# A change to a kernel

A Trainium2 kernel in raw Bass. Each change is traced through the code before it is run; then its result is given, and at the end why.

## The inputs

From the reference program:

~~~python
D_MODEL = 1024
BATCH = 1
SEQ = 256
DEPTH = 2
HEAD_DIM = 64
MOBA_HEADS = 8
MOBA_BLOCK = 256
MOBA_TOPK = 3
SB_HEADS = 8
MLA_HEADS = 8
MLA_Q_LORA = 256
MLA_KV_LORA = 128
MLA_NOPE = 64
MLA_ROPE = 32
MLA_V = 64
MLA_QK = MLA_NOPE + MLA_ROPE
ROPE_THETA = 500000.0
PARTIAL_ROT = HEAD_DIM // 4
Q_BLOCK = 128
D_FF = 2816
N_BRANCH = 3
BRANCH_W = 512
N_SUB = 3
EPS = 1e-6
MOBA_W = MOBA_HEADS * HEAD_DIM
SB_W = SB_HEADS * HEAD_DIM
SPLIT_1 = 3 * MOBA_W
SPLIT_2 = SPLIT_1 + 3 * SB_W
SPLIT_3 = SPLIT_2 + MLA_Q_LORA
SPLIT_4 = SPLIT_3 + MLA_KV_LORA
SPLIT_5 = SPLIT_4 + MLA_ROPE
N_IN = SPLIT_5 + N_BRANCH * D_MODEL
ROPE_THETA_2 = 10000.0
NORM_EPS = 1e-6
BIG = 1e9
NSA_HEADS = 8
NSA_KV_GROUPS = 2
NSA_HEADS_PER_GROUP = NSA_HEADS // NSA_KV_GROUPS
CMP_BLOCK = 32
CMP_STRIDE = 16
CMP_HIDDEN = 256
SLC_BLOCK = 64
SLC_TOPK = 16
WINDOW = 512
NSA_WIDTH = NSA_HEADS * HEAD_DIM
NSA_KV_WIDTH = NSA_KV_GROUPS * HEAD_DIM
DIFF_HEADS = 4
DIFF_QK_WIDTH = DIFF_HEADS * 2 * HEAD_DIM
def setup_inputs(seed=0):
    out = dict(first_inputs(seed))
    for name, value in second_inputs(seed + 1).items():
        if name != "x":
            out[name + "_2"] = value
    return out
def setup_inputs(seed=0):
    import zlib
    import numpy as np
    out = dict(_drawn_inputs(seed))
    spreads = {}
    factors = {'mla_q_norm': 4.281,
     'cmp_pos_k_2': 25.289,
     'cmp_k_w2_2': 2.675,
     'cmp_pos_v_2': 5.178,
     'diff_lq1_2': 4.712,
     'diff_lk1_2': 8.0,
     'diff_lq2_2': 3.483,
     'diff_lk2_2': 8.0,
     'diff_subln_2': 4.208,
     'sgu_norm_2': 8.0,
     'b_merge_2': 8.0,
     'sgu_b_2': 3.443,
     'ffn_norm_2': 2.92}
    for name, (base, spread) in spreads.items():
        noise = np.random.default_rng([zlib.crc32(name.encode()), seed]).standard_normal(out[name].shape)
        drawn = base * np.exp(spread * noise) if base else spread * noise
        out[name] = __import__('jax').numpy.asarray(drawn.astype(out[name].dtype))
    for name, factor in factors.items():
        out[name] = (out[name] * factor).astype(out[name].dtype)
    return out
~~~

## The kernel

This version passes the check below. Parts that the changes do not touch are left out, as marked.

~~~python
import math
from collections import Counter
from contextlib import ExitStack, contextmanager
import numpy as np
import concourse.bass as bass
from concourse import mybir
F32 = mybir.dt.float32
F32R = mybir.dt.float32r
I32 = mybir.dt.int32
ALU = mybir.AluOpType
ACT = mybir.ActivationFunctionType
AX = mybir.AxisListType
P = 128
S = 256
D = 1024
KD = D // P
DEPTH = 2
FF = 2816
HD = 64
HEADS = 8
NJ = FF // 256
TW = 2048
RING = 3
# ... lines 24 to 26 left out
MLA_QK = MLA_NOPE + MLA_ROPE
# ... lines 28 to 96 left out
    "tile_used": 75, "ug_ready": 1, "vq_ready": 1, "vr_ready": 1, "vs_ready": 1, "vsum_ready": 1, "wt_ready":
# ... lines 98 to 113 left out
        for turn, per in self.loops:
# ... lines 115 to 117 left out
    def counts(self, name):
        self.n[name] += 1
        return self.sems[name], UNIT.get(name, 1)
    def next(self, name, k=1):
        self.n[name] += k
        return self.sems[name], self.value(name, self.n[name])
    def nth(self, name, n):
        assert n >= 1, (name, n)
        return self.sems[name], self.value(name, n)
    @contextmanager
    def loop(self, count, per):
        before = Counter(self.n)
# ... lines 130 to 138 left out
def build(nc, w, ada, xin, cin, posin, const_in, block1_in, par1_in, block2_in, norms2_in, final_in, out):
    ctx = ExitStack()
    with ctx:
# ... lines 142 to 144 left out
        whi = sb("whi", [RING, TW], F32R)
        wlo = sb("wlo", [RING, TW], F32R)
        x = sb("x", [2, D])
        hx = sb("hx", [2, KD, S], F32R)
        hhi, hlo = hx[:, 0, :, :], hx[:, 1, :, :]
        yhi = sb("yhi", [2, 4, S], F32R)
# ... lines 151 to 160 left out
        bufB = sb("bufB", [2, 384])
        bufC = sb("bufC", [2, 384])
# ... lines 163 to 181 left out
        rsum = sb("rsum", [2, 2])
# ... lines 183 to 190 left out
        ps = ctx.enter_context(nc.psum_tensor("ps", [P, 8, 512], F32))
# ... lines 192 to 194 left out
        def c1(name):
            a, b = BLOCK1[name]
            return blk[:, a:b]
# ... lines 198 to 203 left out
        sq = set_a[:, 0:8, :]
# ... lines 205 to 260 left out
        cq_raw = set_a[:, 12:15, :]
        kr = merged[64:96, 7, :]
        gs = ff[:, :, :]
# ... lines 264 to 281 left out
        od = set_a[:, 8:12, :]
# ... lines 283 to 285 left out
        vg = set_a[:, 4:8, :].rearrange("p (t c) s -> p t (c s)", t=2)
# ... lines 287 to 292 left out
        early = adat[:, :, :].rearrange("p a (c s) -> p (a c) s", s=S)
        late = cact[:, :].rearrange("p (c s) -> p c s", s=S)
        def gates_at(n, half):
            return early[:, 4 * half:4 * half + 4, :] if n == 1 else late if (n, half) == (2, 1) else gs
# ... lines 297 to 303 left out
        class Instance:
            def __init__(self, q, k, units, scale, turns, values, pair_units, rows, double_turn, fused=False,
                         halves=True):
# ... lines 307 to 312 left out
        moba = Instance(q_moba, k_moba, 8, HD ** -0.5, 8, lambda u, kb: head_values(va, u, kb), 2,
                        lambda u: (64 * (u % 2), 64 * (u % 2) + 64), True)
        mla = Instance(q_mla, k_mla, 8, MLA_QK ** -0.5, 8, lambda u, kb: head_values(vm, u, kb), 2,
# ... lines 316 to 318 left out
        nsa = Instance(q_nsa, k_nsa, 16, HD ** -0.5, 16,
                       lambda u, kb: (v_slc, v_win)[nsa_branch(u)][:, kb, 128 + HD * (u // 8):128 + HD * (u // 8) + HD], 4,
                       lambda u: (64 * (u % 2), 64 * (u % 2) + 64), True)
        diff = Instance(q_sb, k_sb, 8, HD ** -0.5, 4, lambda u, kb: vb[:, kb, 128 * u:128 * u + 128], 1,
                        lambda u: (0, 128), False, fused=True)
        @block.sync
        def _(sp):
# ... lines 326 to 348 left out
        def _(pe):
            T = Tally(pe, sems)
            mm = nc.tensor.matmul
            free6 = [None]
            fresh_h = [False]
            def blocks(out_ap, pairs, start=True, stop=True, skip=False):
                last = None
                for i, (sh, sl, mh, ml) in enumerate(pairs):
                    first, end = i == 0, i == len(pairs) - 1
                    mm(out_ap, sh, mh, start=start and first, stop=False, skip_group_check=skip)
                    mm(out_ap, sh, ml, start=False, stop=False, skip_group_check=skip)
                    last = mm(out_ap, sl, mh, start=False, stop=stop and end, skip_group_check=skip)
                return last
            def tile():
                slot = T.n["lo_ready"] % RING
                pe.wait_ge(*T.next("lo_ready"))
                return slot
            def wait_bank6():
                if free6[0]:
                    pe.wait_ge(*T.nth(*free6[0]))
            def open_fill():
                k = T.n["fills"]
                T.n["fills"] += 1
# ... lines 372 to 378 stand in the diff
                        for i in range(chunks):
                            col = k * width + i * P
                            last = blocks(ps[:, bank, i * S:(i + 1) * S],
                                          [(whi[:, slot, col:col + P], wlo[:, slot, col:col + P],
                                            hhi[:, k, :], hlo[:, k, :])],
                                          start=(k == 0 and i == 0), stop=(k == KD - 1), skip=True)
# ... lines 385 to 395 stand in the diff
                                  [(hhi[:, k, t * P:(t + 1) * P], hlo[:, k, t * P:(t + 1) * P],
                                    whi[:, slot, k * S:(k + 1) * S], wlo[:, slot, k * S:(k + 1) * S])
                                   for k in range(KD)])
                return last
            def project(kind):
                slot = tile()
                bank = open_fill()
                last = features(bank, slot) if kind == "features" else tokens(bank, slot)
                last.then_inc(*T.counts("tile_used"))
# ... lines 405 to 436 left out
            def scores(ins, units):
                k = T.n["s_ready"]
                n = len(units)
                if units[0] >= 2:
                    pe.wait_ge(*T.nth("sm_ready", k + n - 2))
                for lo, hi, at in ((0, 128, slice(0, 128)), (128, 256, slice(128, 384))):
                    for i, u in enumerate(units):
                        last = mm(ps[:, (k + i) % 2, at], ins.q(u, lo, hi), ins.k(u, 0, hi), start=True, stop=True)
                        if lo:
                            last.then_inc(*T.counts("s_ready"))
            def turn(ins, u):
                k = T.n["t_ready"]
                pe.wait_ge(*T.next("p_ready"))
                back = 1 if ins.double_turn else 0
                if u > back:
                    pe.wait_ge(*T.nth("pt_ready", k - back))
                bank = 7 if ins.double_turn and u % 2 else 2
                src = bufB[:, 0 if ins.fused else u % 2, :]
                for i in range(3):
                    last = nc.tensor.transpose(ps[:, bank, i * P:(i + 1) * P], src[:, i * P:(i + 1) * P], ident)
                last.then_inc(*T.counts("t_ready"))
# ... lines 458 to 462 left out
            def weigh_whole(ins, u):
                open_pair()
                pe.wait_ge(*T.next("pt_ready"))
                o = ps[:, 3, 0:S]
                pT = bufC[:, u % 2, :]
                mm(o, ins.values(u, 0), pT[:, 0:256], start=True, stop=False, skip_group_check=True)
                mm(o[:, 128:256], ins.values(u, 1), pT[:, 256:384], start=False, stop=True, skip_group_check=True)\
                    .then_inc(*T.counts("o_ready"))
            def weigh(ins, u, ready, before=lambda u: None):
# ... lines 472 to 474 left out
                units = (u, u + 1)
# ... lines 476 to 482 left out
                for i in range(2):
                    mm(o[i], ins.values(units[i], 0), bufC[:, i, 0:256], start=first, stop=False,
                       skip_group_check=True)
                for i in range(2):
# ... lines 487 to 493 stand in the diff
                        elif s % 2 == 0:
                            scores(ins, (s, s + 1))
# ... lines 496 to 508 stand in the diff
            def sticks(beside):
                for s in range(HEADS + 3):
                    if s < HEADS and s % 2 == 0:
# ... lines 512 to 517 left out
                        for i in range(2):
                            mm(ps[:, (k + i) % 2, 256:384], k_sb(s + i, 128, 256), q_sb(s + i, 128, 256),
                               start=True, stop=True).then_inc(*T.counts("z_ready"))
# ... lines 521 to 541 stand in the diff
                if bank == 4:
                    pe.wait_ge(*T.nth("pj_out", T.n["fills"]))
                elif k >= 1:
                    pe.wait_ge(*T.nth("m_free", k))
                for i in range(4):
                    last = blocks(ps[:, bank + i // 2, (i % 2) * S:(i % 2 + 1) * S],
# ... lines 548 to 553 stand in the diff
            def wait_pairs():
                pe.wait_ge(*T.nth("y_ready", T.n["pairs"]))
            def output_projection(gate=None):
# ... lines 557 to 562 left out
                for c_ in range(2):
                    slot = tile()
                    rows(slot, 0, c_, 0)
                    rows(slot, 0, c_, 1).then_inc(*T.counts("tile_used"))
                pe.wait_ge(*T.next("ml_ready"))
                pe.wait_ge(*T.nth("pj_out", T.n["fills"]))
# ... lines 569 to 574 left out
                    rows(slot, 1, c_, 1).then_inc(*T.counts("tile_used"))
# ... lines 576 to 598 left out
                    features_wide(bank, slot).then_inc(*T.counts("tile_used"))
# ... lines 600 to 612 left out
                last.then_inc(*T.counts("tile_used"))
# ... lines 614 to 630 left out
            with T.loop(DEPTH, LAYER1):
# ... lines 632 to 636 left out
                for i in range(4):
                    project("features")
                    if i:
                        pe.wait_ge(*T.nth("pj_out", T.n["fills"] - 1))
                        rotate(c1("perm_moba"), set_a[:, 2 * i - 2:2 * i, :], ps[:, 6, :])
                project("tokens")
                pe.wait_ge(*T.nth("pj_out", T.n["fills"] - 1))
                rotate(c1("perm_moba"), set_a[:, 6:8, :], ps[:, 6, :])
                project("tokens")
# ... lines 646 to 662 stand in the diff
                    if s == 0:
                        slot = tile()
                        bank = open_fill()
                        blocks(ps[0:96, bank, 0:S], [(whi[:, slot, k * 96:(k + 1) * 96],
# ... lines 667 to 672 stand in the diff
                        mm(stat[:, 0, :], c1("inv256"), sq[:, 1, :], start=False, stop=True)
                        mm(stat[:, 1, :], c1("inv128"), sq[:, 2, :], start=True, stop=True)\
# ... lines 675 to 680 left out
                    elif s == 2:
                        slot = tile()
                        wait_h(3)
                        for i in range(4):
# ... lines 685 to 692 left out
                            last.then_inc(*T.counts("tile_used" if i == 3 else "part_ready"))
                        pe.wait_ge(*T.nth("pj_out", T.n["fills"] - 4))
                        rotate(c1("perm_mla")[64:96, 64:128], kr, ps[64:128, 6, 0:S])
                    elif s == 4:
# ... lines 697 to 707 left out
                        for t in range(2):
# ... lines 709 to 711 left out
                            last = blocks(ps[:, bank, :],
                                          [(smallhi[:, 512 + t * P:512 + (t + 1) * P],
# ... lines 714 to 737 stand in the diff
                merge_gate()
# ... lines 739 to 742 left out
            with T.loop(DEPTH, LAYER2) as layer:
# ... lines 744 to 748 left out
                pe.wait_ge(*T.nth("pj_out", T.n["fills"] - 1))
                rotate(c2("perm_half"), set_a[:, 0:2, :], ps[:, 6, :])
                project("features")
                pe.wait_ge(*T.nth("pj_out", T.n["fills"] - 1))
                rotate(c2("perm_half"), set_a[:, 2:4, :], ps[:, 6, :])
                for i in range(2):
                    slot = tile()
                    features(open_fill(), slot, chunks=1).then_inc(*T.counts("part_ready"))
                    tokens(open_fill(), slot).then_inc(*T.counts("tile_used"))
                    pe.wait_ge(*T.nth("pj_out", T.n["fills"] - 1))
                    rotate(c2("perm_half"), set_a[:, 8 + 2 * i:10 + 2 * i, :], ps[:, 6, :])
                slot = tile()
                features(open_fill(), slot, width=128, chunks=1).then_inc(*T.counts("tile_used"))
# ... lines 762 to 779 left out
                        last.then_inc(*T.counts("tile_used"))
# ... lines 781 to 823 left out
                pe.wait_ge(*T.nth("pj_out", T.n["fills"]))
                pe.wait_ge(*T.nth("rope_done", T.n["rot_ready"]))
                def beside_nsa(s):
# ... lines 827 to 829 left out
                    if s in (1, 3):
# ... lines 831 to 837 stand in the diff
                        return None
                    h = nsa_head(u)
                    return lambda o: mm(o, vcm[0:N_CMP, h // 4, :], pcT[:, 2 * h:2 * h + 2, :]
# ... lines 841 to 859 stand in the diff
                    pe.wait_ge(*T.next("sq_ready"))
                    for j in range(2):
# ... lines 862 to 868 stand in the diff
                    for n in range(2):
                        last = mm(ps[:, g // 2, (g % 2) * S + n * P:(g % 2) * S + (n + 1) * P],
# ... lines 871 to 876 stand in the diff
                merge_gate()
# ... lines 878 to 886 left out
        def _(act):
            T = Tally(act, sems)
            A = nc.scalar.activation
            def split_high():
# ... lines 891 to 893 left out
                if k - (RING - 1) >= 1:
                    act.wait_ge(*T.nth("tile_used", k - (RING - 1)))
                A(whi[:, slot, :], raw[:, slot, :], ACT.Copy).then_inc(*T.counts("hi_ready"))
            def split_ahead():
                if T.n["hi_ready"] < T.n["tile_used"] + RING:
                    split_high()
            def tile_done(wait=True):
                split_ahead()
                if wait:
                    act.wait_ge(*T.next("tile_used"))
                else:
                    T.n["tile_used"] += 1
            def taken(rows=P):
                bank = 4 + T.n["pj_out"] % 2
                return ps[0:rows, bank, :]
            def take(dst, scale=1.0, rows=P):
                A(dst, taken(rows).rearrange("p (a s) -> p a s", a=2) if len(dst.shape) == 3 else taken(rows),
                  ACT.Copy, scale=scale).then_inc(*T.counts("pj_out"))
# ... lines 912 to 986 left out
            def pair_taken(dst, n_units):
                T.n["o_ready"] += n_units
                act.wait_ge(*T.nth("o_ready", T.n["o_ready"]))
                A(dst, ps[:, 3, 0:S], ACT.Copy).then_inc(*T.counts("yhi_ready"))
            def exps(ins, u, t0):
                act.wait_ge(*T.next("sm_ready"))
                if u >= 2:
                    act.wait_ge(*T.nth("t_ready", t0 + (u // 2 if ins.fused else u - 1)))
                for i, (a, b) in enumerate(((0, 128), (128, 384))):
                    last = A(bufB[:, u % 2, a:b], bufA[:, u % 2, a:b], ACT.Exp, bias=nmax[:, u % 2, i:i + 1],
                             scale=-1.0, accum_out=esum[:, u % 2, i:i + 1])
                last.then_inc(*T.counts("e_ready"))
            def turned(ins, u, o0):
                act.wait_ge(*T.next("t_ready"))
                if u >= 2:
                    act.wait_ge(*T.nth("o_ready", o0 + u - 1))
                bank = 7 if ins.double_turn and u % 2 else 2
# ... lines 1004 to 1035 stand in the diff
                    if s < HEADS:
                        act.wait_ge(*T.next("zm_ready"))
                        if s >= 2:
                            act.wait_ge(*T.nth("r_ready", r0 + s - 1))
# ... lines 1040 to 1060 left out
            def gate_into(dst, n, half, i, free):
                tile_done()
                act.wait_ge(*T.nth("m_free", T.n["gates"] // 2 + free))
                c0 = n * KD + 4 * half + 2 * i
                bank = taken()
                for j in range(2):
                    last = A(dst[:, 2 * i + j, :], bank[:, j * S:(j + 1) * S], ACT.Tanh, scale=0.5,
                             bias=gate_b[:, c0 + j:c0 + j + 1])
                last.then_inc(*T.counts("pj_out"))
            def merge_step(k, n, half, later=False):
# ... lines 1071 to 1115 left out
                    act.wait_ge(*T.next("tile_used"))
# ... lines 1117 to 1127 left out
                T.n["tile_used"] += 1
# ... lines 1129 to 1145 left out
            with T.loop(DEPTH, LAYER1) as layer:
                sublayer_begin(modf[:, 0, 8:16], modf[:, 0, 0:8])
                with act.If(layer < 1):
                    act.wait_ge(sems["raw_full1"], 16)
                    A(whi[:, 1, :], raw[:, 1, :], ACT.Copy).then_inc(sems["hi_ready"], 1)
# ... lines 1151 to 1154 left out
                    take(set_a[:, 2 * i:2 * i + 2, :])
                for i in range(2):
# ... lines 1157 to 1178 stand in the diff
                        for i in range(3):
                            act.wait_ge(*T.next("t2_ready"))
# ... lines 1181 to 1191 left out
                    elif s == 4:
# ... lines 1193 to 1195 left out
                        act.wait_ge(*T.next("part_ready"))
                        take(vm[:, 0, :])
# ... lines 1198 to 1211 stand in the diff
                sublayer_begin(modf[:, 2, 8:16], modf[:, 2, 0:8])
                ffn(False)
            with T.loop(DEPTH, LAYER2) as layer:
# ... lines 1215 to 1272 left out
                def beside_nsa(s):
                    if s in (1, 3):
                        tile_done()
                        take(vb[:, :, (s // 2) * S:(s // 2 + 1) * S])
# ... lines 1277 to 1295 stand in the diff
                squares(od, 4, None, sq_od)
                act.drain()
# ... lines 1298 to 1306 left out
                A(rsum[:, 0, :], rsum[:, 0, :], ACT.Exp, scale=-0.5).then_inc(*T.counts("vr_ready"))
# ... lines 1308 to 1333 left out
        def _(v):
            T = Tally(v, sems)
            tt, ts, stt = nc.vector.tensor_tensor, nc.vector.tensor_scalar, nc.vector.scalar_tensor_tensor
# ... lines 1337 to 1348 left out
            def tile_done(wait=True):
                if T.n["lo_ready"] < T.n["tile_used"] + RING:
                    split_low()
                if wait:
                    v.wait_ge(*T.next("tile_used"))
                else:
                    T.n["tile_used"] += 1
# ... lines 1356 to 1446 left out
            def masks(ins, u, e0):
                bank = T.n["s_ready"] % 2
                v.wait_ge(*T.next("s_ready"))
                if u >= 2:
                    v.wait_ge(*T.nth("e_ready", e0 + u - 1))
                apart()
                for i, (a, b, m) in enumerate(((0, 128, c("negmask")[:, 128:256]), (128, 384, c("negmask")))):
                    last = nc.vector.tensor_tensor_reduce(bufA[:, u % 2, a:b], ps[:, bank, a:b], m, -ins.scale, 3e38,
                                                          ALU.add, ALU.min, nmax[:, u % 2, i:i + 1])
                last.then_inc(*T.counts("sm_ready"))
            def norms(ins, u, factor):
# ... lines 1458 to 1475 left out
            def pair_low(n, pair):
                v.wait_ge(*T.next("yhi_ready"))
                tt(ylo[:, n % 2, pair, :], ps[:, 3, 0:S],
# ... lines 1479 to 1498 stand in the diff
                    if 2 <= s <= HEADS + 1:
                        u = s - 2
                        v.wait_ge(*T.next("r_ready"))
                        tt(bufA[:, u % 2, :], bufA[:, u % 2, :], ps[:, 2, 0:384], ALU.add)\
                            .then_inc(*T.counts("arg_ready"))
# ... lines 1504 to 1510 left out
                    if 1 <= s <= HEADS:
                        u = s - 1
                        v.wait_ge(*T.next("l_ready"))
                        stt(out=bufB[:, u % 2, :], in0=bufA[:, u % 2, :], scalar=0.0, in1=bufB[:, u % 2, :],
                            op0=ALU.max, op1=ALU.add).then_inc(*T.counts("sp_ready"))
# ... lines 1516 to 1520 left out
            def merge_step(k, n, half, later=False, at=gs, bank=6):
# ... lines 1522 to 1539 left out
            def last_modulation(i):
                ada_unit(modc[:, 2, i:i + 1])
# ... lines 1542 to 1629 left out
                T.n["tile_used"] += 1
# ... lines 1631 to 1676 left out
            with T.loop(DEPTH, LAYER1) as layer:
# ... lines 1678 to 1691 left out
                tile_done(False)
                rope(set_a[:, 6:8, :], set_a[:, 6:8, :], rot6, over(cos1, 2), over(sin1, 2), rstd[:, :, :])
# ... lines 1694 to 1704 stand in the diff
                def beside_sticks(s):
                    if s == 0:
# ... lines 1707 to 1712 stand in the diff
                            stt(out=set_a[:, 4 + i, :], in0=cq_raw[:, i, :], scalar=g, in1=rstd[:, i // 2, :],
# ... lines 1714 to 1739 left out
                    if s < 8:
# ... lines 1741 to 1752 stand in the diff
                ffn(ada_units=2, ada_if=layer < DEPTH - 1, after=lambda: (gate_of(2, 0.5), new_gate()))
# ... lines 1754 to 1756 left out
            with T.loop(DEPTH, LAYER2) as layer:
# ... lines 1758 to 1822 left out
                tt(l30, l30, over(c("cmask01"), HEADS), ALU.mult).then_inc(*T.counts("cp_ready"))
                tile_done(False)
                T.n["pj_out"] += 1
                def beside_nsa(s):
# ... lines 1827 to 1859 stand in the diff
                               in1=yhi[:, 1, i, :].bitcast(F32), op0=ALU.mult, op1=ALU.subtract)
                last.then_inc(*T.counts("ol_ready"))
# ... lines 1862 to 1895 left out
        def _(g):
# ... lines 1897 to 1941 left out
    half = HD // 2
# ... lines 1943 to 2006 left out
    def merge(gates, g0, branch, n_, halves=(0, 1)):
        for half in halves:
# ... lines 2009 to 2027 left out
        last = inp["mix_w_branch"][l, 2]
# ... lines 2029 to 2051 left out
        for half in range(2):
# ... lines 2053 to 2113 left out
~~~

## The check

Each version is built for the chip and then run in the instruction-level simulator with its race detector on. The run must end, and the outputs must be finite and agree with the reference within bounds. A version can fail by a data race, a semaphore race, a deadlock, NaN or inf, wrong values, a read of memory that it has not written, or a refusal by the build. The simulator fills memory that was never written with NaN and refuses most reads of bytes that still belong to an earlier tile.

## Change 1, to the kernel above

~~~diff
--- before.py
+++ after.py
@@ -372,7 +372,7 @@
                 if k >= 2:
                     pe.wait_ge(*T.nth("pj_out", k - 1))
                 return 4 + k % 2
-            def features(bank, slot, width=256, nk=KD, chunks=2):
+            def features(bank, slot, width=256, chunks=2):
                 if fresh_h[0]:
                     for k in range(KD):
                         pe.wait_ge(*T.next("h_ready"))
@@ -385,11 +385,19 @@
                     fresh_h[0] = False
                     return last
                 for i in range(chunks):
-                    last = blocks(ps[:, bank, i * S:(i + 1) * S],
-                                  [(whi[:, slot, k * width + i * P:k * width + (i + 1) * P],
-                                    wlo[:, slot, k * width + i * P:k * width + (i + 1) * P],
-                                    hhi[:, k, :], hlo[:, k, :]) for k in range(nk)])
+                    last = chunk(bank, slot, i, width)
                 return last
+            def chunk(bank, slot, i, width=256):
+                return blocks(ps[:, bank, i * S:(i + 1) * S],
+                              [(whi[:, slot, k * width + i * P:k * width + (i + 1) * P],
+                                wlo[:, slot, k * width + i * P:k * width + (i + 1) * P],
+                                hhi[:, k, :], hlo[:, k, :]) for k in range(KD)])
+            def features_around(between):
+                slot = tile()
+                bank = open_fill()
+                chunk(bank, slot, 0)
+                between()
+                chunk(bank, slot, 1).then_inc(*T.counts("tile_used"))
             def tokens(bank, slot):
                 for t in range(2):
                     last = blocks(ps[:, bank, t * S:(t + 1) * S],
@@ -487,7 +495,7 @@
                     mm(o[i][:, 128:256], ins.values(units[i], 1), bufC[:, i, 256:384], start=False, stop=True,
                        skip_group_check=True).then_inc(*T.counts("o_ready"))
             def attend(ins, beside, before=lambda u: None, first_turn=lambda: None):
-                for s in range(ins.units + (2 if ins.fused else 3)):
+                for s in range(ins.units - 2):
                     if s < ins.units:
                         if not ins.halves:
                             scores(ins, (s,))
@@ -496,13 +504,13 @@
                     if s == 2:
                         first_turn()
                     if not ins.fused:
-                        if 2 <= s <= ins.units + 1:
+                        if s >= 2:
                             turn(ins, s - 2)
                         if s >= 4 and s % 2 == 0:
                             weigh(ins, s - 4, "pt_ready", before)
                     beside(s)
                     if ins.fused:
-                        if 1 <= s <= ins.units and s % 2 == 0:
+                        if s >= 2 and s % 2 == 0:
                             turn(ins, s // 2 - 1)
                         if s >= 3 and s % 2:
                             weigh_whole(ins, s // 2 - 1)
@@ -521,21 +529,22 @@
                     if s >= 4 and s % 2 == 0:
                         weigh(stick, s - 4, "w_ready")
                     beside(s)
-                    if 1 <= s <= HEADS:
-                        u = s - 1
-                        pe.wait_ge(*T.next("sp_ready"))
-                        if u >= 1:
-                            pe.wait_ge(*T.nth("arg_ready", T.n["r_ready"]))
-                        sp_ = bufB[:, u % 2, :]
-                        mm(ps[:, 2, 0:256], c1("neg_lower"), sp_[:, 0:256], start=True, stop=False,
-                           skip_group_check=True)
-                        mm(ps[:, 2, 128:256], c1("neg_ones"), sp_[:, 256:384], start=False, stop=True,
-                           skip_group_check=True)
-                        mm(ps[:, 2, 256:384], c1("neg_lower"), sp_[:, 256:384], start=True, stop=True,
-                           skip_group_check=True).then_inc(*T.counts("r_ready"))
+                    if 1 <= s < HEADS:
+                        sums(s - 1)
+            def sums(u):
+                pe.wait_ge(*T.next("sp_ready"))
+                if u >= 1:
+                    pe.wait_ge(*T.nth("arg_ready", T.n["r_ready"]))
+                sp_ = bufB[:, u % 2, :]
+                mm(ps[:, 2, 0:256], c1("neg_lower"), sp_[:, 0:256], start=True, stop=False,
+                   skip_group_check=True)
+                mm(ps[:, 2, 128:256], c1("neg_ones"), sp_[:, 256:384], start=False, stop=True,
+                   skip_group_check=True)
+                mm(ps[:, 2, 256:384], c1("neg_lower"), sp_[:, 256:384], start=True, stop=True,
+                   skip_group_check=True).then_inc(*T.counts("r_ready"))
             def merge_gate():
                 project("features")
-            def merge_branch(n, bank=6):
+            def merge_branch(n, bank=6, between=lambda: None):
                 slot = tile()
                 k = T.n["merges"]
                 T.n["merges"] += 1
@@ -548,6 +557,8 @@
                                   [(whi[:, slot, kk * 512 + i * P:kk * 512 + (i + 1) * P],
                                     wlo[:, slot, kk * 512 + i * P:kk * 512 + (i + 1) * P],
                                     yhi[:, n % 2, kk, :], ylo[:, n % 2, kk, :]) for kk in range(4)])
+                    if i == 0:
+                        between()
                 last.then_inc(*T.counts("tile_used"))
                 if bank == 6:
                     free6[0] = ("m_free", T.n["merges"])
@@ -646,17 +657,18 @@
                 pe.wait_ge(*T.nth("pj_out", T.n["fills"]))
                 pe.wait_ge(*T.nth("rope_done", T.n["rot_ready"]))
                 def beside_moba(s):
-                    if s < 4:
-                        project("features")
-                    elif s < 6:
-                        project("tokens")
-                    elif s == 6:
-                        project("features")
-                    elif s == 7:
-                        slot = tile()
-                        features(open_fill(), slot, width=128, chunks=1).then_inc(*T.counts("tile_used"))
+                    project("features" if s < 4 else "tokens")
                 attend(moba, beside_moba)
-                pe.wait_ge(*T.nth("pj_out", T.n["fills"]))
+                scores(moba, (6, 7))
+                turn(moba, 4)
+                weigh(moba, 2, "pt_ready")
+                features_around(lambda: turn(moba, 5))
+                slot = tile()
+                features(open_fill(), slot, width=128, chunks=1).then_inc(*T.counts("tile_used"))
+                turn(moba, 6)
+                weigh(moba, 4, "pt_ready")
+                turn(moba, 7)
+                pe.wait_ge(*T.nth("pj_out", T.n["fills"] - 1))
                 def rotate_q(i):
                     rotate(c1("perm_mla")[64:96, 64:128], set_a[64:96, 2 * i:2 * i + 2, :], ps[64:128, 6, :])
                 def beside_sticks(s):
@@ -667,6 +679,7 @@
                                                       wlo[:, slot, k * 96:(k + 1) * 96],
                                                       hhi[:, k, :], hlo[:, k, :]) for k in range(KD)])\
                             .then_inc(*T.counts("tile_used"))
+                        weigh(moba, 6, "pt_ready")
                         wait_bank6()
                         pe.wait_ge(*T.next("sq_ready", 2))
                         mm(stat[:, 0, :], c1("inv256"), sq[:, 0, :], start=True, stop=False)
@@ -714,24 +727,31 @@
                                             smalllo[:, 512 + t * P:512 + (t + 1) * P], wv[0], wv[1])])
                             last.then_inc(*T.counts("tile_used" if t == 1 else "part_ready"))
                             rotate_q(2 + t)
-                    elif s in (5, 8):
-                        if s == 5:
-                            wait_bank6()
+                    elif s == 5:
+                        wait_bank6()
                         merge_branch(0)
+                    elif s == 8:
+                        merge_branch(0, between=lambda: sums(7))
                 sticks(beside_sticks)
-                wait_pairs()
                 pe.wait_ge(*T.nth("pj_out", T.n["fills"]))
                 pe.wait_ge(*T.nth("rope_done", T.n["rot_ready"]))
                 pe.wait_ge(*T.next("kr_ready"))
                 def beside_mla(s):
-                    if s < 6:
-                        if s % 3 == 2:
-                            merge_branch(1)
-                        else:
-                            merge_gate()
-                    elif s in (6, 8):
+                    if s == 2:
+                        wait_pairs()
+                    if s % 3 == 2:
+                        merge_branch(1)
+                    else:
                         merge_gate()
                 attend(mla, beside_mla)
+                scores(mla, (6, 7))
+                turn(mla, 4)
+                weigh(mla, 2, "pt_ready")
+                features_around(lambda: turn(mla, 5))
+                turn(mla, 6)
+                weigh(mla, 4, "pt_ready")
+                features_around(lambda: turn(mla, 7))
+                weigh(mla, 6, "pt_ready")
                 merge_gate()
                 wait_pairs()
                 merge_branch(2)
@@ -831,7 +851,7 @@
                         project("tokens")
                     elif s in (5, 7):
                         project("features")
-                    elif s in (9, 11, 13, 15):
+                    elif s in (9, 11, 13):
                         merge_gate()
                 def compressed(u):
                     if nsa_branch(u):
@@ -841,19 +861,34 @@
                                         .rearrange("p a t -> p (a t)"), start=True, stop=False,
                                         skip_group_check=True)
                 attend(nsa, beside_nsa, compressed, lambda: pe.wait_ge(*T.next("ct_out")))
-                pe.wait_ge(*T.nth("pj_out", T.n["fills"]))
-                wait_pairs()
+                scores(nsa, (14, 15))
+                turn(nsa, 12)
+                weigh(nsa, 10, "pt_ready", compressed)
+                turn(nsa, 13)
+                def behind_13():
+                    turn(nsa, 14)
+                    weigh(nsa, 12, "pt_ready", compressed)
+                features_around(behind_13)
+                turn(nsa, 15)
+                pe.wait_ge(*T.nth("pj_out", T.n["fills"] - 1))
                 pe.wait_ge(*T.nth("rope_done", T.n["rot_ready"]))
                 def beside_diff(s):
                     if s in (0, 2):
                         project("tokens")
-                    elif s in (3, 4, 6, 8):
+                        if s == 0:
+                            weigh(nsa, 14, "pt_ready", compressed)
+                    elif s in (3, 4):
                         merge_gate()
-                    elif s in (5, 9):
-                        if s == 5:
-                            wait_bank6()
+                    elif s == 5:
+                        wait_bank6()
                         merge_branch(0)
                 attend(diff, beside_diff)
+                scores(diff, (6, 7))
+                features_around(lambda: turn(diff, 2))
+                weigh_whole(diff, 2)
+                features_around(lambda: turn(diff, 3))
+                weigh_whole(diff, 3)
+                merge_branch(0)
                 merge_gate()
                 wait_bank6()
                 for i in range(2):
@@ -862,7 +897,6 @@
                         last = mm(ps[:, 6 + i, j * S:(j + 1) * S], c2("inv128"), sq_od[:, 2 * i + j, :],
                                   start=True, stop=True)
                     last.then_inc(*T.counts("stat_ready"))
-                merge_gate()
                 pe.wait_ge(*T.next("vs_ready"))
                 pe.wait_ge(*T.next("wt_ready"))
                 for g in range(4):
@@ -871,6 +905,7 @@
                                   vg[:, n, g * P:(g + 1) * P], c2("sgu_wT")[:, g * P:(g + 1) * P],
                                   start=True, stop=True)
                 last.then_inc(*T.counts("sg_ready"))
+                merge_gate()
                 pe.wait_ge(*T.next("ol_ready"))
                 free6[0] = None
                 merge_branch(1)
@@ -1004,32 +1039,32 @@
                 A(bufC[:, u % 2, :], ps[:, bank, 0:384], ACT.Copy).then_inc(*T.counts("pt_ready"))
             def attend(ins, n, beside):
                 t0, o0 = T.n["t_ready"], T.n["o_ready"]
-                for s in range(ins.units + (2 if ins.fused else 3)):
-                    last = not ins.fused and ins.units - 1 <= s <= ins.units + 1
-                    if last:
-                        turned(ins, s - 2, o0)
+                for s in range(ins.units - 2):
                     split_ahead()
-                    if s < ins.units:
-                        exps(ins, s, t0)
+                    exps(ins, s, t0)
                     if not ins.fused:
-                        if 2 <= s < ins.units - 1:
+                        if s >= 2:
                             turned(ins, s - 2, o0)
                         if s >= 3 and (s - 2) % ins.pair_units == 0:
                             pair_taken(yhi[:, n % 2, (s - 3) // ins.pair_units, :], ins.pair_units)
                     beside(s)
                     if ins.fused:
-                        if 1 <= s <= ins.units and s % 2 == 0:
+                        if s >= 2 and s % 2 == 0:
                             turned(ins, s // 2 - 1, o0)
+                return t0, o0
             def sticks(n, beside):
                 r0, o0 = T.n["r_ready"], T.n["o_ready"]
                 for s in range(HEADS + 3):
-                    split_ahead()
+                    if s < HEADS:
+                        split_ahead()
                     if 2 <= s <= HEADS + 1:
                         u = s - 2
                         act.wait_ge(*T.next("arg_ready"))
                         if u >= 2:
                             act.wait_ge(*T.nth("o_ready", o0 + u - 1))
                         A(bufC[:, u % 2, :], bufA[:, u % 2, :], ACT.Exp).then_inc(*T.counts("w_ready"))
+                    if s >= HEADS:
+                        split_ahead()
                     latent = s in (2, 4)
                     if latent:
                         beside(s)
@@ -1157,22 +1192,28 @@
                     tile_done()
                     take(va[:, :, i * S:(i + 1) * S])
                 def beside_moba(s):
-                    if s >= 8:
-                        return
                     tile_done()
                     if s < 4:
                         take(set_b[:, 2 * s:2 * s + 2, :], scale=HD ** -0.5 if s < 2 else 1.0)
-                    elif s < 6:
+                    else:
                         take(vb[:, :, (s - 4) * S:(s - 3) * S])
-                    elif s == 6:
-                        take(cq_raw[:, 0:2, :])
-                    else:
-                        A(cq_raw[:, 2, :], taken()[:, 0:S], ACT.Copy).then_inc(*T.counts("pj_out"))
-                attend(moba, 0, beside_moba)
+                t0, o0 = attend(moba, 0, beside_moba)
+                exps(moba, 6, t0)
+                turned(moba, 4, o0)
+                pair_taken(yhi[:, 0, 1, :], 2)
+                split_ahead()
+                turned(moba, 5, o0)
+                exps(moba, 7, t0)
+                tile_done()
+                take(cq_raw[:, 0:2, :])
+                tile_done()
+                A(cq_raw[:, 2, :], taken()[:, 0:S], ACT.Copy).then_inc(*T.counts("pj_out"))
+                turned(moba, 6, o0)
+                pair_taken(yhi[:, 0, 2, :], 2)
+                turned(moba, 7, o0)
                 def beside_sticks(s):
                     if s == 0:
-                        A(sq[:, 0:2, :], cq_raw[:, 0:2, :], ACT.Square).then_inc(*T.counts("sq_ready"))
-                        A(sq[:, 2, :], cq_raw[:, 2, :], ACT.Square).then_inc(*T.counts("sq_ready"))
+                        pair_taken(yhi[:, 0, 3, :], 2)
                         root(2)
                         tile_done()
                         A(kr, ps[64:96, 4 + T.n["pj_out"] % 2, 0:S], ACT.Copy).then_inc(*T.counts("pj_out"))
@@ -1198,14 +1239,25 @@
                         tile_done()
                         take(vm[:, 1, :])
                         act.wait_ge(*T.next("kr_ready"))
+                act.drain()
+                A(sq[:, 0:2, :], cq_raw[:, 0:2, :], ACT.Square).then_inc(*T.counts("sq_ready"))
+                A(sq[:, 2, :], cq_raw[:, 2, :], ACT.Square).then_inc(*T.counts("sq_ready"))
                 sticks(1, beside_sticks)
-                def beside_mla(s):
-                    if s < 6:
-                        merge_step(s % 3, 1, s // 3)
-                    elif s in (6, 8):
-                        merge_step(s // 8, 2, 0)
                 use_exp_tanh()
-                attend(mla, 2, beside_mla)
+                t0, o0 = attend(mla, 2, lambda s: merge_step(s % 3, 1, s // 3))
+                split_ahead()
+                turned(mla, 4, o0)
+                pair_taken(yhi[:, 0, 1, :], 2)
+                exps(mla, 6, t0)
+                turned(mla, 5, o0)
+                exps(mla, 7, t0)
+                merge_step(0, 2, 0)
+                split_ahead()
+                turned(mla, 6, o0)
+                pair_taken(yhi[:, 0, 2, :], 2)
+                turned(mla, 7, o0)
+                merge_step(1, 2, 0)
+                pair_taken(yhi[:, 0, 3, :], 2)
                 last_merge()
                 use_ln_exp()
                 output_projection(False)
@@ -1277,19 +1329,39 @@
                     elif s in (5, 7):
                         tile_done()
                         take(u_act[:, s - 5:s - 3, :])
-                    elif s in (9, 11, 13, 15):
+                    elif s in (9, 11, 13):
                         gate_into(gates_at(1, (s - 9) // 4), 1, (s - 9) // 4, (s - 9) // 2 % 2, 0)
-                attend(nsa, 0, beside_nsa)
+                t0, o0 = attend(nsa, 0, beside_nsa)
+                split_ahead()
+                exps(nsa, 14, t0)
+                turned(nsa, 12, o0)
+                pair_taken(yhi[:, 0, 2, :], 4)
+                turned(nsa, 13, o0)
+                exps(nsa, 15, t0)
+                turned(nsa, 14, o0)
+                gate_into(gates_at(1, 1), 1, 1, 1, 0)
+                turned(nsa, 15, o0)
                 def beside_diff(s):
                     if s in (0, 2):
                         tile_done()
                         take(vg[:, :, s // 2 * S:(s // 2 + 1) * S])
-                    elif s in (3, 4, 6, 8):
-                        half = s // 6
-                        gate_into(gs, 0, half, (3, 4, 6, 8).index(s) % 2, half)
-                    elif s in (5, 9):
+                        if s == 0:
+                            pair_taken(yhi[:, 0, 3, :], 4)
+                    elif s in (3, 4):
+                        gate_into(gs, 0, 0, s - 3, 0)
+                    elif s == 5:
                         tile_done(False)
-                attend(diff, 1, beside_diff)
+                t0, _ = attend(diff, 1, beside_diff)
+                o0 = T.n["o_ready"]
+                split_ahead()
+                turned(diff, 2, o0)
+                exps(diff, 6, t0)
+                exps(diff, 7, t0)
+                gate_into(gs, 0, 1, 0, 1)
+                split_ahead()
+                turned(diff, 3, o0)
+                gate_into(gs, 0, 1, 1, 1)
+                tile_done(False)
                 T.n["o_ready"] += 4
                 A(vg[:, :, :], vg[:, :, :], ACT.Gelu_apprx_tanh)
                 act.wait_ge(*T.next("y_ready", 8))
@@ -1479,20 +1551,24 @@
                    yhi[:, n % 2, pair, :].bitcast(F32), ALU.subtract).then_inc(*T.counts("y_ready"))
             def attend(ins, n, beside, factor=lambda u: None):
                 e0, o0 = T.n["e_ready"], T.n["o_ready"]
-                for s in range(ins.units + (2 if ins.fused else 3)):
-                    if s < ins.units:
-                        masks(ins, s, e0)
-                    if 1 <= s <= ins.units:
+                for s in range(ins.units - 2):
+                    early = ins.halves and s >= 2 and s % 2 == 0
+                    if early:
+                        norms(ins, s - 1, factor(s - 1))
+                    masks(ins, s, e0)
+                    if s >= 1 and not early:
                         norms(ins, s - 1, factor(s - 1))
                     if not ins.fused and s >= 3 and (s - 2) % ins.pair_units == 0:
                         pair_low(n, (s - 3) // ins.pair_units)
                     beside(s)
                     if ins.fused:
                         if s >= 3 and s % 2:
-                            v.wait_ge(*T.nth("o_ready", o0 + s // 2))
-                            nc.vector.tensor_copy(od[:, s // 2 - 1, :], ps[:, 3, 0:S])\
-                                .then_inc(*T.counts("y_ready"))
+                            whole_taken(s // 2 - 1, o0)
                 T.n["o_ready"] += ins.turns
+                return e0, o0
+            def whole_taken(u, o0):
+                v.wait_ge(*T.nth("o_ready", o0 + u + 1))
+                nc.vector.tensor_copy(od[:, u, :], ps[:, 3, 0:S]).then_inc(*T.counts("y_ready"))
             def sticks(n, beside):
                 w0 = T.n["w_ready"]
                 for s in range(HEADS + 3):
@@ -1694,11 +1770,22 @@
                 tile_done(False)
                 T.n["pj_out"] += 6
                 def beside_moba(s):
-                    if s < 8:
-                        tile_done(False)
-                        T.n["pj_out"] += 1
-                        last_modulation(s)
-                attend(moba, 0, beside_moba)
+                    tile_done(False)
+                    T.n["pj_out"] += 1
+                    last_modulation(s)
+                e0, _ = attend(moba, 0, beside_moba)
+                norms(moba, 5, None)
+                masks(moba, 6, e0)
+                masks(moba, 7, e0)
+                pair_low(0, 1)
+                norms(moba, 6, None)
+                tile_done(False)
+                norms(moba, 7, None)
+                last_modulation(6)
+                tile_done(False)
+                last_modulation(7)
+                T.n["pj_out"] += 2
+                pair_low(0, 2)
                 def rope_q(i):
                     q_ = set_a[64:96, 2 * i:2 * i + 2, :]
                     rope(q_, q_, rot6[64:96], over(cosm, 2), over(sinm, 2), rstd[64:96, :, :])
@@ -1707,6 +1794,7 @@
                         tile_done(False)
                         T.n["pj_out"] += 1
                         T.n["sq_ready"] += 2
+                        pair_low(0, 3)
                         root()
                         for i in range(3):
                             g = p1("q_norm", i, 1) if i < 2 else p1("kv_norm")
@@ -1741,12 +1829,21 @@
                         last_modulation(8 + s)
                 sticks(1, beside_sticks)
                 def beside_mla(s):
-                    if s < 6:
-                        merge_step(s % 3, 1, s // 3)
+                    merge_step(s % 3, 1, s // 3)
+                    if s < 5:
                         last_modulation(16 + s)
-                    elif s in (6, 8):
-                        merge_step(s // 8, 2, 0)
-                attend(mla, 2, beside_mla)
+                e0, _ = attend(mla, 2, beside_mla)
+                norms(mla, 5, None)
+                masks(mla, 6, e0)
+                masks(mla, 7, e0)
+                pair_low(2, 1)
+                norms(mla, 6, None)
+                last_modulation(21)
+                merge_step(0, 2, 0)
+                norms(mla, 7, None)
+                pair_low(2, 2)
+                merge_step(1, 2, 0)
+                pair_low(2, 3)
                 last_merge(lambda half: last_modulation(22 + half))
                 output_projection(False, lambda: (gate_of(1, 1.0), new_gate(), shift_scale(2), new_gain()))
                 sublayer_begin()
@@ -1827,33 +1924,52 @@
                     if s in (3, 5, 7, 9):
                         q_ = set_b[:, s - 3:s - 1, :]
                         rope(q_, q_, rot6, over(cos2, 2), over(sin2, 2), rstd[:, :, :])
-                    if s < 16 and s % 2:
+                    if s % 2:
                         tile_done(False)
                         T.n["pj_out"] += 1
                 def branch_gate(u):
                     return gts[:, :, 3 * nsa_head(u) + 1 + nsa_branch(u)]
-                attend(nsa, 0, beside_nsa, branch_gate)
+                e0, _ = attend(nsa, 0, beside_nsa, branch_gate)
+                norms(nsa, 13, branch_gate(13))
+                masks(nsa, 14, e0)
+                masks(nsa, 15, e0)
+                pair_low(0, 2)
+                norms(nsa, 14, branch_gate(14))
+                norms(nsa, 15, branch_gate(15))
+                tile_done(False)
+                T.n["pj_out"] += 1
                 def beside_diff(s):
                     if s in (0, 2):
                         tile_done(False)
                         T.n["pj_out"] += 1
-                    elif s in (3, 4, 5, 6, 8, 9):
-                        i = (3, 4, 5, 6, 8, 9).index(s)
-                        merge_step(i % 3, 0, i // 3)
-                attend(diff, 1, beside_diff)
+                    elif s == 1:
+                        pair_low(0, 3)
+                    else:
+                        merge_step(s - 3, 0, 0)
+                e0, o0 = attend(diff, 1, beside_diff)
+                norms(diff, 5, None)
+                masks(diff, 6, e0)
+                masks(diff, 7, e0)
+                norms(diff, 6, None)
+                norms(diff, 7, None)
+                whole_taken(2, o0)
+                merge_step(0, 0, 1)
+                merge_step(1, 0, 1)
+                whole_taken(3, o0)
+                merge_step(2, 0, 1)
                 v.wait_ge(*T.next("vq_ready"))
                 tt(rsum[:, 0, :], esum[:, :, 0], esum[:, :, 1], ALU.add).then_inc(*T.counts("vsum_ready"))
                 T.n["sq_ready"] += 2
+                v.wait_ge(*T.next("vr_ready"))
+                for t in range(2):
+                    last = ts(vg[:, t, :], vg[:, t, :], rsum[:, 0, t:t + 1], None, ALU.mult)
+                last.then_inc(*T.counts("vs_ready"))
                 split_low()
                 for i in range(2):
                     root()
                     for j in range(2):
                         tt(odt[:, 2 * i + j, :], od[:, 2 * i + j, :], rstd[:, j, :], ALU.mult)\
                             .then_inc(*T.counts("odt_ready"))
-                v.wait_ge(*T.next("vr_ready"))
-                for t in range(2):
-                    last = ts(vg[:, t, :], vg[:, t, :], rsum[:, 0, t:t + 1], None, ALU.mult)
-                last.then_inc(*T.counts("vs_ready"))
                 for i in range(4):
                     v.wait_ge(*T.next("oh_ready"))
                     last = stt(out=ylo[:, 1, i, :], in0=odt[:, i, :], scalar=lam[:, 5:6],
~~~

### Trace

1. Hunks in order.
- PE `features`: loses `nk`. New `chunk` and `features_around(between)` cover one tile, one bank of 4/5 and one `tile_used`.
- PE `attend`: loop cut to `ins.units - 2` steps.
- PE `sticks`: `sums(u)` pulled out, run for s = 1..7; `merge_branch` gets `between`.
- PE moba tail unrolled. Its last `weigh` goes into `beside_sticks(0)`, and `sums(7)` into `merge_branch(0)` at s = 8.
- PE mla, nsa and diff tails unrolled; nsa's last weigh goes into `beside_diff(0)`.
- ACT `attend` returns `t0, o0`. In `sticks`, `split_ahead` moves behind the exp for s >= 8.
- ACT tails unrolled, with moba's pair 3 taken in `beside_sticks(0)` and nsa's pair 3 in `beside_diff(0)`. The squares move before `sticks`.
- DVE: `norms` before `masks` on even s where `halves`, `whole_taken`, unrolled tails, `vs_ready` earlier.

2. `features_around`: `tile()`, `open_fill()`, chunk 0 in columns 0:256, `between()`, chunk 1 in 256:512. The between work writes bank 2, 7 or 3, never 4 or 5. Chunk 1 opens its own group with `start=True`. That clears written-bits, not data, and chunk 0 is complete by then. The accumulation holds.

3. Moba tail, PE against ACT. `scores(moba,(6,7))` has k = 6, n = 2 and waits for sm_ready 6, given by `masks(5)` in the loop. `turn(4)` waits for p_ready 5 and pt_ready 3; ACT's loop turned units 0..3. `exps(6)` waits for t_ready t0+5, which is turn 4, issued before anything that needs `exps(6)`. `exps(7)` waits for t0+6, and turn 5 lies inside `features_around`, needing only `norms(5)`. `turned(5)` waits for o0+4, given by `weigh(moba, 2)`. No cycle shows.

4. DVE in the same place: `norms(5)` needs exps 5, from the loop. `masks(6)` waits for e0+5 and `masks(7)` for e0+6, both met by exps 0..5. `pair_low(0,1)` waits for ACT's second `pair_taken`. `norms(6)` follows `exps(6)`. The order closes without waiting on itself.

5. Could the moved squares hit live q data? `sq` is set_a 0..7 and the squares write chunks 0..2. All moba scores were consumed, since ACT waited for every sm_ready through `exps(7)`. cq_raw was written by ACT itself, and `act.drain()` stands between.

6. How do the ACT's o_ready counts move when pair 3 slides into the next phase? Call the value at moba's start B. Loop s = 4 takes pair 0 (B+2), the tail takes pair 1 (B+4) and pair 2 (B+6). Then `sticks(1, beside_sticks)` starts with `r0, o0 = T.n["r_ready"], T.n["o_ready"]`, so o0 = B+6. Only afterwards does `beside_sticks(0)` run `pair_taken(yhi[:, 0, 3, :], 2)`, taking the tally to B+8. The local `o0` stays at B+6. Formerly pair 3 was taken in `attend` at s = 9, so o0 was B+8.

7. The consumer is `if u >= 2: act.wait_ge(*T.nth("o_ready", o0 + u - 1))` before `A(bufC[:, u % 2, :], bufA..., ACT.Exp)`. On PE the stick weigh of units 0, 1 gives B+9 and B+10.
- u = 2 at s = 4: the guard needs B+9, the weigh of unit 0, the last reader of bufC[0]. The wait now asks for B+7, already met by the moba pair 3 take, which waited for B+8.
- u = 4 at s = 6: needs B+11, asks for B+9.
- u = 6 at s = 8: needs B+13, asks for B+11.

8. Does another wait order exp(2) behind the weigh of unit 0? The exp waits for arg_ready 3, which DVE gives after r_ready 3. That comes from PE `sums(2)` at s = 3. PE's `weigh(stick, 0, "w_ready")` stands at s = 4, behind `sums(2)` and the z scores of units 4 and 5. Its matmuls read `bufC[:, i, 0:256]` and `bufC[:, i, 256:384]`. So arg_ready 3 says nothing of that weigh. ACT's r_ready waits at s <= 3 reach at most r0+2. The weigh does wait for w_ready of units 0 and 1, but that orders it after exp(1), not before exp(2).

9. Could `split_ahead` at s = 4 supply the order? With `hi_ready < tile_used + RING` it waits for tile_used k - 2, a count ACT's own tally has already reached. The s = 4 PE tile comes in `beside(s)`, after the weigh, and ACT's `beside(4)` is called after the exp. The left-out ACT lines of `sticks` stand later in the step than the exp. DVE's lines before the arg step at s = 4 may wait for z_ready, which PE gives ahead of the weigh. Nothing printed closes it.

10. Odd units: u = 3 at s = 5 waits for arg_ready 4, from `sums(3)` at PE s = 4, after the weigh. The Trainium skill, "TensorE: Matmul & The Clock Gate", states that matmuls start and complete in program order, so bufC[1] is guarded transitively. Only even units are bare.

11. The nsa to diff handover has the same shape: ACT `attend(diff)` captures o0 before nsa's pair 3. Inside it only `turned` 0 and 1 run, which skip the o wait. The tail re-reads `o0 = T.n["o_ready"]` after `attend`, so `turned(2)` and `turned(3)` ask for the right counts. Closed there; sticks has no such re-read.

12. DVE: `T.n["o_ready"] += ins.turns` runs in `attend` and nsa adds 16, so diff's o0 for `whole_taken` is right.

13. Mla: `turned(4)`, pair 1, `exps(6)`, `turned(5)`, `exps(7)` against PE's scores, turn 4, weigh 2, turn 5 meets in order. PE's `wait_pairs` at mla s = 2 stands before `merge_branch(1)`, the first reader of stick pairs. Diff: `exps(6)` and `exps(7)` want t0+3, given by turn 2 between the chunks. `weigh_whole(diff, 2)` wants turned(2), issued before them. No deadlock found.

14. Sums: `sums(7)` at s = 8 waits for sp_ready 8, given on DVE at s = 8 in a line printed ahead of the left-out end of the step. The z and l work for unit 7 is in earlier steps.

15. Ranking: no cycle and no illegal operand found. The stale `o0` leaves exp(2)'s write of bufC[0] unordered with the weigh of unit 0 in the first layer. Values may well come out right by timing, but a race detector checks ordering. The forecast is a data race on `bufC` between ScalarE and TensorE in the stick attention.

Verdict before the run: it fails with a data race (chance of passing: 5 in 100).

### Result

The version failed with a data race.

~~~text
RaceCondition: Single-core race (core 0)
WRITE(bufC) without proper synchronization with prior op READ(bufC) which is PE instruction #1947, but this WRITE is only synchronized with PE instructions through #1942.
Prior Instruction I-1931 :  PE Matmult wait:S[w_ready]>=R[PE_tmp_1775] out=[dt.float32@ps_set+1536:[[4096, 64], [1, 256]]] in=[dt.float32@bufC_set:[[768, 128], [1, 256]], dt.float32@set_b_set+2048:[[3072, 128], [1, 64]]] start_tensor_calc=True stop_tensor_calc=False tile_size=(128, 64) tile_position=(0, 0) 
Current Instruction I-7772 : ACT Activation wait:S[o_ready]>=R[Activation_tmp_7769] out=[dt.float32@bufC_set:[[768, 128], [1, 384]]] in=[dt.float32@bufA_set:[[768, 128], [1, 384]], 0, 1, 0] func=ActivationFunctionType.Exp  update:S[w_ready]++1
~~~

## Trying a fix

Steps 6 to 8 found this: I-7772, the Exp waiting on o_ready, overwrites bufC while ordered only through PE #1942, short of read #1947 (I-1931). The capture must count moba's two pending units. Adding 2 there keeps pair 3 deferred; diff already re-reads its base.

~~~diff
--- before.py
+++ after.py
@@ -1054,5 +1054,5 @@
                 return t0, o0
             def sticks(n, beside):
-                r0, o0 = T.n["r_ready"], T.n["o_ready"]
+                r0, o0 = T.n["r_ready"], T.n["o_ready"] + 2
                 for s in range(HEADS + 3):
                     if s < HEADS:
~~~

The Exp of unit 2 now waits for B+9, units 4 and 6 for B+11 and B+13, each the weigh that last read the same half of bufC. PE issues those weighs on w_ready of earlier units only, so no cycle arises. The tally itself is unchanged, so later pair takes keep their counts. The remaining risk is a second fault behind this one in the unrolled mla, nsa or diff tails, whose helpers are partly left out. Chance of passing: 84 in 100.

The patched version passed the check.

The run confirms that the wait was two short; it was not run on a chip. The patch cures the fault and gives up no part of the change; `diff`, which re-reads `o0` after `attend`, needs no mending. One claim in the forecast is too strong: that PE issues the weighs "on w_ready of earlier units only". They also stand behind `sums` and its `sp_ready` wait in program order, and `weigh` has left-out lines, so that part was a guess.

## Why change 1 failed

The deciding rule, that a buffer's overwrite must be ordered after its last reader on another engine, by its own wait or through another, comes from the code's own waits and the message. The earlier kernel took moba's last pair inside `attend`, before `sticks` captured `o0`, so the same guard asked for B+9. The Trainium skill's architecture page says engines run in parallel and synchronize only through semaphores, so a chip could also overwrite the weights before PE reads them (not run).

The trace in hindsight. The forecast was right, and by the real cause; steps 6 to 8 decided it. Step 6 is false in one detail: it says pair 3 was taken "in `attend` at s = 9"; `(s - 2) % ins.pair_units == 0` with 2 fails at 9, so it was s = 10. The value B+8 is unaffected. Step 9 rested partly on left-out lines, among them those that set `k` in `split_high`; the message confirms that nothing there ordered the pair. Step 3 says that turn 5 needs only `norms(5)`, but `turn` also waits for `pt_ready` 4, which `turned(3)` in ACT's loop gives, so no cycle arises. Step 14's placing of the z and l work rests on left-out lines. The patched version supports the closures in steps 3, 4 and 11 to 14 in the simulator.

To carry over. When a pipeline's tail is moved into the next phase, check every base count captured at that phase's entry, such as `o0`: increments of the earlier phase that are tallied only after the capture leave the waits built on that base short by that number, which is a fault wherever no other wait gives the order.
